# A change to a kernel

A Trainium2 kernel in raw Bass. Each change is traced through the code before it is run; then its result is given, and at the end why.

## The inputs

From the reference program:

~~~python
D_MODEL = 1024
BATCH = 1
SEQ = 1024
DEPTH = 1
MLSTM_HEADS = 4
MLSTM_HEAD_DIM = 256
MLSTM_WIDTH = MLSTM_HEADS * MLSTM_HEAD_DIM
MLSTM_CHUNK = 64
CONV_WIDTH = 4
ATTN_GROUPS = ((128, 1), (512, 4), (2048, 16))
N_GROUPS = len(ATTN_GROUPS)
HEADS_PER_GROUP = 4
ATTN_HEAD_DIM = 128
ATTN_HEADS = N_GROUPS * HEADS_PER_GROUP
ATTN_QKV_WIDTH = ATTN_HEADS * ATTN_HEAD_DIM
ATTN_OUT_WIDTH = HEADS_PER_GROUP * ATTN_HEAD_DIM
ROPE_DIM = ATTN_HEAD_DIM // 4
ROPE_THETA = 500000.0
EPS = 1e-6
IN_SPLITS = (MLSTM_WIDTH, MLSTM_WIDTH, MLSTM_WIDTH, MLSTM_WIDTH, MLSTM_HEADS, MLSTM_HEADS,
             ATTN_QKV_WIDTH, ATTN_QKV_WIDTH, ATTN_QKV_WIDTH, ATTN_OUT_WIDTH, D_MODEL, D_MODEL)
IN_WIDTH = sum(IN_SPLITS)
kernel_name = 'hybrid_mlstm_dilated_attn_block'
_drawn_inputs = setup_inputs
def setup_inputs(seed: int = 0) -> dict:
    key = jax.random.key(seed)
    ks = jax.random.split(key, 20)
    f32 = jnp.float32
    def nrm(k, shape, s):
        return jax.random.normal(k, shape, f32) * s
    x = nrm(ks[0], (BATCH, SEQ, D_MODEL), 1.0)
    c = nrm(ks[1], (BATCH, D_MODEL), 1.0)
    positions = (jax.random.randint(ks[2], (BATCH, 1), 0, 1024) + jnp.arange(SEQ)[None, :]).astype(jnp.int32)
    w_ada = nrm(ks[3], (DEPTH, D_MODEL, 3 * D_MODEL), D_MODEL ** -0.5)
    b_ada = nrm(ks[4], (DEPTH, 3 * D_MODEL), 0.02)
    g_norm = 1.0 + nrm(ks[5], (DEPTH, D_MODEL), 0.02)
    w_in = nrm(ks[6], (DEPTH, D_MODEL, IN_WIDTH), D_MODEL ** -0.5)
    b_igate = nrm(ks[7], (DEPTH, MLSTM_HEADS), 0.1)
    b_fgate = 3.0 + 3.0 * jax.random.uniform(ks[8], (DEPTH, MLSTM_HEADS), f32)
    w_conv = nrm(ks[9], (DEPTH, CONV_WIDTH, MLSTM_WIDTH), CONV_WIDTH ** -0.5)
    b_conv = nrm(ks[10], (DEPTH, MLSTM_WIDTH), 0.02)
    w_q_mlstm = nrm(ks[11], (DEPTH, MLSTM_HEADS, MLSTM_HEAD_DIM, MLSTM_HEAD_DIM), MLSTM_HEAD_DIM ** -0.5)
    w_k_mlstm = nrm(ks[12], (DEPTH, MLSTM_HEADS, MLSTM_HEAD_DIM, MLSTM_HEAD_DIM), MLSTM_HEAD_DIM ** -0.5)
    g_mlstm_head = 1.0 + nrm(ks[13], (DEPTH, MLSTM_HEADS, MLSTM_HEAD_DIM), 0.02)
    skip_mlstm = 1.0 + nrm(ks[14], (DEPTH, MLSTM_WIDTH), 0.02)
    w_out_mlstm = nrm(ks[15], (DEPTH, MLSTM_WIDTH, D_MODEL), MLSTM_WIDTH ** -0.5)
    w_out_attn = nrm(ks[16], (DEPTH, ATTN_OUT_WIDTH, D_MODEL), ATTN_OUT_WIDTH ** -0.5)
    w_out = nrm(ks[17], (DEPTH, D_MODEL, D_MODEL), D_MODEL ** -0.5)
    g_final = 1.0 + nrm(ks[18], (D_MODEL,), 0.02)
    return {'x': x, 'c': c, 'positions': positions, 'w_ada': w_ada, 'b_ada': b_ada,
            'g_norm': g_norm, 'w_in': w_in, 'b_igate': b_igate, 'b_fgate': b_fgate,
            'w_conv': w_conv, 'b_conv': b_conv, 'w_q_mlstm': w_q_mlstm, 'w_k_mlstm': w_k_mlstm,
            'g_mlstm_head': g_mlstm_head, 'skip_mlstm': skip_mlstm, 'w_out_mlstm': w_out_mlstm,
            'w_out_attn': w_out_attn, 'w_out': w_out, 'g_final': g_final}
def setup_inputs(seed=0):
    import zlib
    import numpy as np
    out = dict(_drawn_inputs(seed))
    spreads = {}
    factors = {'g_norm': 3.55,
     'b_igate': 64.0,
     'b_conv': 5.349,
     'g_mlstm_head': 64.0,
     'skip_mlstm': 24.437,
     'g_final': 8.685}
    for name, (base, spread) in spreads.items():
        noise = np.random.default_rng([zlib.crc32(name.encode()), seed]).standard_normal(out[name].shape)
        drawn = base * np.exp(spread * noise) if base else spread * noise
        out[name] = __import__('jax').numpy.asarray(drawn.astype(out[name].dtype))
    for name, factor in factors.items():
        out[name] = (out[name] * factor).astype(out[name].dtype)
    return out
~~~

## The kernel

This version passes the check below. Parts that the changes do not touch are left out, as marked.

~~~python
from contextlib import ExitStack
import numpy as np
import concourse.bass as bass
from concourse import mybir
F32, F32R, I32 = mybir.dt.float32, mybir.dt.float32r, mybir.dt.int32
ACT, ALU, AX = mybir.ActivationFunctionType, mybir.AluOpType, mybir.AxisListType
P = 128
D = 1024
S = 1024
KT = D // P
HALF = 512
HEADS, DH = 4, 256
NCH = S // P
# ... lines 14 to 17 left out
NEG = -1e30
SCALE = 128.0 ** -0.5
KSCALE = DH ** -0.5
MAIN = 18
CHUNKS = MAIN + 1
FOLD = 2
MERGE0 = HEADS * CHUNKS
XA, VA, OA, QKV, ZA, ZB = 0, 2, 4, 6, 15, 17
# ... lines 26 to 32 stand in the diff
    return 3 if i == 0 else 1
def chunk(i, n):
    return i * CHUNKS + n + (n >= (3 if i == 0 else FOLD))
def fold_chunk(i):
    return i * CHUNKS + (3 if i == 0 else FOLD)
class Steps:
    def __init__(self, eng, sem, turn=0, per_turn=0):
        self.eng, self.sem, self.base, self.per, self.n = eng, sem, turn * per_turn, per_turn, 0
# ... lines 41 to 56 left out
def build(nc, a, out):
    with ExitStack() as top:
        def sem(name):
            return top.enter_context(nc.semaphore(name))
        def sb(name, shape, dt=F32, ctx=top):
            return ctx.enter_context(nc.sbuf_tensor(name, shape, dt))
        def dram(name, shape):
            return nc.dram_tensor(name, shape, F32, kind="Internal").ap()
        ps = top.enter_context(nc.psum_tensor("banks", [P, 8, HALF], F32))
        acc_d = dram("gate_products", [P, D])
# ... lines 67 to 74 left out
        ident = sb("ident", [P, P])
        zero = sb("zero", [P, 1])
# ... lines 77 to 80 left out
        with ExitStack() as ctx:
            raw_lo = sb("raw_lo", [P, KT, D], F32, ctx)
# ... lines 83 to 102 left out
        w_in, um_out = [[sem(f"{n}{b}") for b in range(2)] for n in ("w_in", "um_out")]
        kept = [sem("kept0"), sem("kept1")]
        tile_in = [sem(f"tile_in{k}") for k in range(KT + HEADS)]
        w_split, pool_s, proj = sem("w_split"), sem("pool_split"), sem("proj")
# ... lines 107 to 112 left out
        def first_weights(sp, q):
            if q >= 2:
                sp.wait_ge(w_split, q + 1)
            sp.dma_start(ring["wraw"][:, q % 2, :], a["w_all"][q]).then_inc(w_in[q % 2], 16)
        stages = [setup(nc, a, sem, ps, locals()), mix(nc, a, sem, ps, locals()), merge(nc, a, sem, ps, locals()), finish(nc, a, out, sem, ps, locals())]
# ... lines 118 to 140 left out
RING = [("wraw", [P, 2, D], F32), ("whi", [P, 2, D], F32R), ("wlo", [P, 2, D], F32R)]
SETTING = [
    ("s_wada", [P, NADA, D], F32),
# ... lines 144 to 146 left out
    ("s_x2_hi", [P, D], F32R), ("s_x2_lo", [P, D], F32R),
    ("s_xnT", [P, KT, S], F32), ("s_crow", [P, 3, D], F32), ("s_sq", [P, D], F32),
# ... lines 149 to 154 left out
MIXING = [
# ... lines 156 to 162 left out
    ("sm", [P, 2, 2, 2 * P], F32), ("pT", [P, 2, 2, P], F32), ("nm", [P, 2, 2], F32), ("acc", [P, D], F32), ("part", [P, HALF], F32),
# ... lines 164 to 169 left out
FINISHING = [
    ("m_hi", [P, 2, KT, P], F32R), ("m_lo", [P, 2, KT, P], F32R),
    ("gate", [P, D], F32), ("gf", [P, D], F32),
    ("bg", [P, D], F32), ("ones", [P, P], F32), ("x_rows", [P, 2, D], F32), ("y", [P, 2, D], F32), ("yg", [P, 2, D], F32),
    ("junk", [P, D], F32), ("row_stats", [P, 2, 7], F32),
]
def setup(nc, a, sem, ps, T):
    ident, zero, one, band, diag = T["ident"], T["zero"], T["one"], T["band"], T["diag"]
# ... lines 178 to 181 left out
    wraw, whi, wlo = (T["ring"][n] for n in ("wraw", "whi", "wlo"))
    tile_in, w_in, w_split, pool_s, proj = (T[n] for n in ("tile_in", "w_in", "w_split", "pool_s", "proj"))
    small_in, pos_in, g_ready, x2_split = (T[n] for n in ("small_in", "pos_in", "g_ready", "x2_split"))
    wada, gw_raw, gw_hi, gw_lo, gn, bc, ms, xs, _, x2_hi, x2_lo, xnT, crow, sq = T["setting"].values()
    c_in, gw_in = sem("c_in"), sem("gw_in")
    ada_in = [sem(f"ada_in{j}") for j in range(NADA)]
    ada_used, gw_split, consts, setup_s = sem("ada_used"), sem("gw_split"), T["consts"], sem("pool_setup")
    c_sig, c_silu, x_warm, x_sq, x_var, x_root, x_norm, x_turned, x_kept = \
        (sem(n) for n in ("c_sig", "c_silu", "x_warm", "x_sq", "x_var", "x_root", "x_norm", "x_turned", "x_kept"))
    ms_ready, h_full, h_high, h_low, x2_high, dve_s = (sem(n) for n in ("ms_ready", "h_full", "h_high", "h_low", "x2_high", "dve_setup"))
# ... lines 192 to 206 stand in the diff
            sp.dma_start(wada[:, j % NADA, :], a["w_ada_cols"][j]).then_inc(ada_in[j % NADA], 16)
            if j in (6, 8):
                T["first_weights"](sp, j // 2 - 1)
    def gpsimd(pool):
        nc.gpsimd.memset(zero[:], 0.0).then_inc(setup_s, 1)
        nc.gpsimd.memset(ident[:], 0.0).then_inc(setup_s, 1)
        nc.gpsimd.memset(band[:], 0.0).then_inc(setup_s, 1)
# ... lines 214 to 218 left out
        nc.gpsimd.affine_select(out=ident[:], in_=ident[:], compare_op=ALU.not_equal, fill=1.0, base=0,
# ... lines 220 to 222 left out
        nc.gpsimd.affine_select(out=band[:, P:], in_=band[:, P:], compare_op=ALU.is_ge, fill=NEG, base=0,
                                pattern=[[-1, P]], channel_multiplier=1).then_inc(consts, 1)
        nc.gpsimd.affine_select(out=diag[:], in_=diag[:], compare_op=ALU.is_ge, fill=NEG, base=0,
                                pattern=[[-1, P]], channel_multiplier=1).then_inc(consts, 1)
        nc.gpsimd.memset(starts[:, 0::P], 0.0).then_inc(consts, 1)
        nc.gpsimd.memset(one[:], 1.0).then_inc(consts, 1)
        pool.wait_ge(consts, 6)
# ... lines 230 to 247 stand in the diff
            act.sem_inc(T["kept"][b], 1)
        A = nc.scalar.activation
        act.dma_start(gn[:], a["g_cols"]).then_inc(small_in, 16)
        act.dma_start(bc[:], a["b_cols"]).then_inc(small_in, 16)
# ... lines 252 to 258 stand in the diff
            A(xs[:, 2, 4 * b:4 * b + 4], xs[:, 1, 4 * b:4 * b + 4], ACT.Abs_reciprocal_sqrt).then_inc(x_root, 1)
        def square(t):
            act.wait_ge(tile_in[t], 16)
            if t > BY_ACT[0]:
                act.wait_ge(x_sq, t - BY_ACT[0])
            A(sq[:], x_raw[:, t, :], ACT.Square, accum_out=xs[:, 0, t:t + 1]).then_inc(x_sq, 1)
        def keep_turned(t):
            act.wait_ge(x_turned, t + 1)
            for h in range(2):
                A(xnT[:, 4 * h:4 * h + 4, t * P:(t + 1) * P], ps[:, turn_bank(t) + h, :].rearrange("p (k c) -> p k c", k=4),
                  ACT.Copy).then_inc(x_kept, 1)
        def high(k, part):
            act.wait_ge(ms_ready, k + 1)
            A(h_hi[:, k, part], xnT[:, k, part], ACT.Identity, scale=ms[:, 0, k:k + 1], bias=ms[:, 1, k:k + 1]).then_inc(h_high, 1)
        act.wait_ge(consts, 7)
# ... lines 274 to 290 stand in the diff
        for k in range(KT):
            high(k, slice(0, S) if k else slice(HALF, S))
            act.wait_ge(h_high, k + 2)
            A(xnT[:, k, :], xnT[:, k, :], ACT.Identity, scale=ms[:, 0, k:k + 1], bias=ms[:, 1, k:k + 1]).then_inc(h_full, 1)
        act.wait_ge(w_in[0], 32)
        A(x2_hi[:], wraw[:, 0, :], ACT.Copy).then_inc(x2_high, 1)
    def vector(dve):
        step = Steps(dve, dve_s)
# ... lines 299 to 306 stand in the diff
            var, r, w = xs[:, 1, part], xs[:, 2, part], xs[:, 4, part]
            dve.wait_ge(x_sq, sum(t < 4 * b + 4 for t in BY_ACT))
            v.tensor_scalar(var, xs[:, 0, part], 1.0 / D, EPS, ALU.mult, ALU.add).then_inc(x_var, 1)
            dve.wait_ge(x_root, b + 1)
            for out in (xs[:, 3, part], xs[:, 5, part]):
                step(v.scalar_tensor_tensor(w, r, -0.5, r, ALU.mult, ALU.mult))
                step(v.tensor_tensor(w, w, var, ALU.mult))
                step(v.scalar_tensor_tensor(out, w, 1.5, r, ALU.add, ALU.mult))
                r = out
            for t in range(4 * b, 4 * b + 4):
                v.tensor_scalar(x_raw[:, t, :], x_raw[:, t, :], xs[:, 5, t:t + 1], None, ALU.mult).then_inc(x_norm, 1)
        def modulation(k):
            for j in (2, 1):
# ... lines 320 to 323 left out
                v.tensor_tensor_reduce(crow[:, 2, :], wada[:, n % NADA, :], crow[:, 1, :], 1.0,
                                       bc[:, (j - 1) * KT + k:(j - 1) * KT + k + 1], ALU.mult, ALU.add, ms[:, j, k:k + 1])\
                    .then_inc(ada_used, 1)
            dve.wait_ge(ada_used, 2 * k + 2)
            v.scalar_tensor_tensor(ms[:, 0, k:k + 1], ms[:, 2, k:k + 1], 1.0, gn[:, k:k + 1], ALU.add, ALU.mult).then_inc(ms_ready, 1)
        def square(t):
            dve.wait_ge(tile_in[t], 16)
            step(v.tensor_tensor_reduce(crow[:, 2, :], x_raw[:, t, :], x_raw[:, t, :], 1.0, 0.0, ALU.mult, ALU.add, xs[:, 0, t:t + 1]))
        for b in range(2):
            for t in BY_DVE:
# ... lines 334 to 340 stand in the diff
            if k + 1 < KT:
                modulation(k + 1)
            dve.wait_ge(h_full, k + 1)
            v.tensor_tensor(h_lo[:, k, :], xnT[:, k, :], h_hi[:, k, :].bitcast(F32), ALU.subtract).then_inc(h_low, 1)
        dve.wait_ge(x2_high, 1)
# ... lines 346 to 365 stand in the diff
            for d in range(KT):
                mm = t_.transpose(ps[:, turn_bank(t) + d // 4, (d % 4) * P:(d % 4 + 1) * P], x_raw[:, t, d * P:(d + 1) * P],
                                  ident[:])
            mm.then_inc(x_turned, 1)
        for k in range(KT):
            cols = slice(k * P, (k + 1) * P)
            parts = ((whi[:, 0, cols], wlo[:, 0, cols], ps[:, 0:2, :]), (whi[:, 1, cols], wlo[:, 1, cols], ps[:, 6:8, :]),
                     (gw_hi[:, k, :], gw_lo[:, k, :], ps[0:64, 4:6, :]))
            def by_high(j, h):
                w_hi, w_lo, to = parts[j]
                hi = h_hi[:, k, h * HALF:(h + 1) * HALF]
# ... lines 377 to 390 stand in the diff
                pe.wait_ge(h_high, k + 2)
                for j in range(3):
                    for h in range(2):
                        by_high(j, h)
            pe.wait_ge(h_low, k + 1)
            for j, (w_hi, w_lo, to) in enumerate(parts):
                for h in range(2):
                    mm = t_.matmul(to[:, h, :], w_hi, h_lo[:, k, h * HALF:(h + 1) * HALF], start=False, stop=(k == KT - 1))
                    if k == KT - 1:
                        mm.then_inc(g_ready if j == 2 else proj, 1)
    return {"sync": sync, "gpsimd": gpsimd, "tensor": tensor, "scalar": scalar, "vector": vector}
def three_pass(t_, out, w_hi, w_lo, x_hi, x_lo, first, last):
    t_.matmul(out, w_hi, x_hi, start=first, stop=False)
    t_.matmul(out, w_hi, x_lo, start=False, stop=False)
    return t_.matmul(out, w_lo, x_hi, start=False, stop=last)
def mix(nc, a, sem, ps, T):
    ident, zero, band, diag, h_hi, h_lo = (T[n] for n in ("ident", "zero", "band", "diag", "h_hi", "h_lo"))
    rows_d, r1_d, wi_d, stat_d, coef_d, um_d, ua_d = (T[n] for n in ("rows_d", "r1_d", "wi_d", "stat_d", "coef_d", "um_d", "ua_d"))
    w_in, um_out, kept, w_split, pool_s, proj = (T[n] for n in ("w_in", "um_out", "kept", "w_split", "pool_s", "proj"))
    out_used, masked, p_kept, pv_kept, ua_done, ua_out = (T[n] for n in ("out_used", "masked", "p_kept", "pv_kept", "ua_done", "ua_out"))
    wraw, whi, wlo, qa, num1 = (T["kept_on"][n] for n in ("wraw", "whi", "wlo", "qa", "num1"))
# ... lines 412 to 420 left out
    M0, M1, M2, A0, A1, A2 = (ps[:, b, :] for b in range(2, 8))
# ... lines 422 to 452 left out
    def sync(sp):
        def load(q):
            sp.wait_ge(w_split, q + 1)
            sp.dma_start(wraw[:, q % 2, :], a["w_all"][q]).then_inc(w_in[q % 2], 16)
        def turn_gates():
# ... lines 458 to 463 left out
            sp.dma_start(dec[:].rearrange("p h c -> p (h c)"),
                         wi_d.rearrange("(o h) c -> o (h c)", o=1).broadcast_to([P, HEADS * NCH])).then_inc(dec_in, 16)
        def load_gate(j):
            if j:
                sp.wait_ge(acc_used, j)
            sp.dma_start(part[:], a["w_ada_gate"][j // 2 * P:(j // 2 + 1) * P, j % 2 * HALF:(j % 2 + 1) * HALF]).then_inc(acc_in, 16)
# ... lines 470 to 479 left out
        def spread_weights(i):
            sp.wait_ge(coef_out, i * 16 + 16)
            for g in range(GROUPS):
                if g == 2:
                    sp.wait_ge(pv_kept, i * 12 + 13)
                sp.dma_start(cb[g], coef_d[g:g + 1, :].broadcast_to([P, S])).then_inc(cb_in[g], 16)
# ... lines 486 to 491 left out
        for i in range(HEADS):
            for p in range(CHUNKS):
# ... lines 494 to 500 left out
                if p == (3 if i else 5):
                    sp.dma_start(ew_flat, r1_d[i:i + 1, :].broadcast_to([P, S])).then_inc(e_in, 16)
# ... lines 503 to 513 left out
    def gpsimd(pool):
        pool.wait_ge(x2_split, 1)
        pool.sem_inc(w_split, 1)
        for i in range(HEADS):
            for p in range(3 if i == 0 else 0, CHUNKS + (2 if i == HEADS - 1 else 0)):
# ... lines 519 to 521 left out
                nc.gpsimd.tensor_tensor(wlo[:, hi, :], wraw[:, q % 2, :], whi[:, hi, :].bitcast(F32), ALU.subtract).then_inc(w_split, 1)
    def blocks(g, tile):
        return 2 if (g == 0 and tile > 0) or (g == 1 and tile % 2 == 1) else 1
    def tensor(pe):
        t_ = nc.tensor
        for i in range(0, HEADS):
            def project(n, h):
                pe.wait_ge(w_split, chunk(i, n) + 3)
                pe.wait_ge(kept[h], i * MAIN + n + 1)
                for k in range(KT):
                    mm = three_pass(t_, ps[:, h, :], whi[:, n % 2, k * P:(k + 1) * P], wlo[:, n % 2, k * P:(k + 1) * P],
                                    h_hi[:, k, h * HALF:(h + 1) * HALF], h_lo[:, k, h * HALF:(h + 1) * HALF],
                                    k == 0, k == KT - 1)
                mm.then_inc(proj, 1)
# ... lines 536 to 538 left out
            def project_tokens(n, h):
                pe.wait_ge(w_split, chunk(i, n) + 3)
                w_hi, w_lo = (x2_hi[:], x2_lo[:]) if (i, n) == (0, VA) else (whi[:, n % 2, :], wlo[:, n % 2, :])
# ... lines 542 to 555 left out
                for c in range(4 * h, 4 * h + 4):
                    to = ps[:, TOKEN_BANKS[n // 2 * 2][c // 2], (c % 2) * DH:(c % 2 + 1) * DH]
                    for j in range(KT // 2):
                        k = n % 2 * (KT // 2) + j
                        w = slice(j * DH, (j + 1) * DH)
                        mm = three_pass(t_, to, h_hi[:, k, c * P:(c + 1) * P], h_lo[:, k, c * P:(c + 1) * P],
                                        w_hi[:, w], w_lo[:, w], j == 0, j == KT // 2 - 1)
                mm.then_inc(proj, 1)
            def fold_weights():
                pe.wait_ge(w_split, fold_chunk(i) + 3)
                pe.wait_ge(p_kept, i * 12 + 1)
                pe.wait_ge(pv_kept, i * 12 + 1)
                w_hi, w_lo = (w[:, 0, :].rearrange("p (j e d) -> p j e d", j=2, e=2) for w in (whi, wlo))
                for d in range(2):
                    for e in range(2):
                        cols = slice(d * P, (d + 1) * P)
                        mm = three_pass(t_, A1[:, d * DH:(d + 1) * DH], w_hi[:, 0, e, cols], w_lo[:, 0, e, cols],
                                        w_hi[:, 1, e, :], w_lo[:, 1, e, :], e == 0, e == 1)
                mm.then_inc(proj, 2)
            def head_q():
# ... lines 576 to 579 left out
                for j in range(4):
                    pe.wait_ge(qk_kept, i * 4 + j + 1)
                    e, h = j // 2, j % 2
                    for d in range(2):
                        tok = slice(h * HALF, (h + 1) * HALF)
                        mm = three_pass(t_, (M0, M1)[h], fold[:, 0, d, e * P:(e + 1) * P], fold[:, 1, d, e * P:(e + 1) * P],
                                        xc_hi[:, d, tok], xc_lo[:, d, tok], d == 0, d == 1)
                    mm.then_inc(qk_out, 1)
            def scores_and_keys(c):
# ... lines 589 to 592 left out
                for d in range(2):
                    t_.matmul(M0[:, 0:P], xc[:, d, cs], qm[:, d, cs], start=(d == 0), stop=(d == 1))
                for d in range(2):
                    mm = t_.transpose(M0[:, P + d * P:P + (d + 1) * P], xc[:, d, cs], ident[:])
                mm.then_inc(sk_out, 1)
            def numerator(c):
# ... lines 599 to 603 left out
                mm = t_.matmul(M1[:, 0:DH + 1], sw[:, c % 2, :], v1[:, c, 0:DH + 1], start=True, stop=True)
                for d in range(2) if c else ():
                    mm = t_.matmul(M2[:, 0:DH + 1], qm[:, d, c * P:(c + 1) * P], cst[:, d, :], start=(d == 0), stop=(d == 1))
                mm.then_inc(num_out, 1)
            def state_update(c):
                pe.wait_ge(num_kept, i * 8 + c + 2)
                for d in range(2):
                    mm = t_.matmul((M1, M2)[d][:, 0:DH + 1], kw[:, c % 2, d * P:(d + 1) * P], v1[:, c, 0:DH + 1],
                                   start=True, stop=True)
                mm.then_inc(upd_out, 1)
            def turn_output():
                pe.wait_ge(normed, i + 2)
                for j in range(4):
                    if j == 3:
                        pe.wait_ge(out_used, i * 4 + 5)
                    for c in range(4):
                        mm = t_.transpose((M0, M1, M2, M0)[j][:, c * P:(c + 1) * P],
                                          og[:, 4 * (j % 2) + c, (j // 2) * P:(j // 2 + 1) * P], ident[:])
                    mm.then_inc(out_turned, 1)
            def turn_values(g):
# ... lines 624 to 626 left out
                for j in range(2):
                    for c in range(4):
                        k = 4 * j + c
                        mm = t_.transpose((A1, A2)[j][:, c * P:(c + 1) * P], tn[g % 2][:, k * P:(k + 1) * P], ident[:])
                    mm.then_inc(v_turned, 1)
            def attend(g, x):
                if x == 0:
                    turn_values(g)
                if x < 4:
                    pe.wait_ge(roped, i * 6 + 2 * g + 2)
                    pe.wait_ge(masked, i * 24 + 8 * g + 2 * x + 1)
                    for u in range(2):
                        t, b = 2 * x + u, blocks(g, 2 * x + u)
                        mm = t_.matmul(A0[:, u * 2 * P:u * 2 * P + b * P], qa[:, g % 2, 0, t * P:(t + 1) * P],
                                       qa[:, g % 2, 1, (t + 1 - b) * P:(t + 1) * P], start=True, stop=True)
                    mm.then_inc(score_out, 1)
                if x >= 2:
# ... lines 644 to 646 left out
                    for u in range(2):
                        t, b = 2 * (x - 2) + u, blocks(g, 2 * (x - 2) + u)
                        for j in range(b):
                            mm = t_.matmul(A2[:, u * P:(u + 1) * P], vt[:, t + 1 - b + j, :], pT[:, u, j, :],
                                           start=(j == 0), stop=(j == b - 1))
                    mm.then_inc(pv_out, 1)
                if 1 <= x <= 4:
# ... lines 654 to 656 left out
                    for u in range(2):
                        for j in range(blocks(g, 2 * (x - 1) + u)):
                            mm = t_.transpose(A1[:, (2 * u + j) * P:(2 * u + j + 1) * P],
                                              sm[:, (x - 1) % 2, u, j * P:(j + 1) * P], ident[:])
                    mm.then_inc(p_turned, 1)
            for n in range(2 if i == 0 else 0, MAIN):
# ... lines 663 to 667 left out
                if n == 6 and i == 0:
                    pe.wait_ge(gr_in, 16)
                    t_.transpose(M2[:, 0:P], gr[:], ident[:]).then_inc(hc_turned, 1)
# ... lines 671 to 686 left out
    def scalar(act):
        A = nc.scalar.activation
        act.sem_inc(qk_kept, 2)
        act.sem_inc(pv_kept, 1)
        for i in range(0, HEADS):
            def keep(n, h):
                act.wait_ge(proj, product_done(i, n, h))
                src, fn = ps[:, h if (i, n) != (0, 1) else 6 + h, :], ACT.Copy
                tok = slice(h * HALF, (h + 1) * HALF)
# ... lines 696 to 701 left out
                elif n < QKV:
# ... lines 703 to 705 left out
                    src = ps[:, b:b + 2, :].rearrange("p b (c e) -> p (b c) e", e=DH)
                    dst = tn[h].rearrange("p (c e) -> p c e", e=DH) if n % 2 else (v1, og)[n // OA][:, 4 * h:4 * h + 4, 0:DH]
                elif n < ZA:
                    g, j = (n - QKV) // 3, (n - QKV) % 3
                    dst = stored(tn[g % 2] if j == 2 else qa[:, g % 2, j, :], g, h * HALF, HALF)
# ... lines 711 to 720 left out
            def weights_high(q, to, free):
                act.wait_ge(proj, free)
                act.wait_ge(w_in[q % 2], (q // 2 + 1) * 16)
                A(whi[:, to, :], wraw[:, q % 2, :], ACT.Copy).then_inc(w_high, 1)
# ... lines 725 to 730 left out
            def gate_rows():
                act.wait_ge(gate_read, 1)
                act.wait_ge(small_in, 64)
                A(rows[:, 2, :], ps[32:32 + HEADS, 4:6, :], ACT.Abs, bias=gb[32:32 + HEADS, 1:2]).then_inc(gate_abs, 1)
                A(rows[:, 0, :], ps[0:HEADS, 4:6, :], ACT.Identity, bias=gb[0:HEADS, 0:1]).then_inc(gate_abs, 1)
# ... lines 736 to 747 left out
            def o_sigmoid(h):
                act.wait_ge(summed, i * 4 + h + 3)
                part = og[:, 4 * h:4 * h + 4, :]
                A(part, part, ACT.Sigmoid).then_inc(o_sig, 1)
            def z_sigmoid(n):
# ... lines 753 to 756 left out
                A((tn[1], tn[0], tn[1])[n - ZA], (cv[:], sg[:], szb)[n - ZA], ACT.Sigmoid).then_inc(z_sig, 1)
            def conv_sigmoid(q):
# ... lines 759 to 761 left out
                A(sg[:], cv[:], ACT.Sigmoid).then_inc(conv_sig, 1)
            def xc_high(q):
                act.wait_ge(xc_done, i * 2 + q + 1)
                A(xc_hi[:, q, :], xc[:, q, :], ACT.Copy).then_inc(xc_high_done, 1)
            def fold_high():
                act.wait_ge(proj, fold_done(i))
                A(fold[:, 0].rearrange("p d e -> p (d e)"), A1, ACT.Copy, scale=KSCALE).then_inc(fold_split, 1)
            def head_keep():
                act.wait_ge(ua_done, i + 1)
                for j in range(4):
                    e, h = j // 2, j % 2
                    act.wait_ge(qk_out, i * 4 + j + 1)
                    A(qm[:, e, h * HALF:(h + 1) * HALF], (M0, M1)[h], ACT.Copy).then_inc(qk_kept, 1)
            def head_decays():
                act.wait_ge(hc_turned, 1)
                turned = M2[:, 0:P].rearrange("p (h q c) -> p h q c", h=HEADS, q=4)
                A(hc[:, :, 0, :], turned[:, :, 0, :], ACT.Copy).then_inc(hc_done, 1)
# ... lines 779 to 787 left out
            def inter(c):
# ... lines 789 to 792 left out
                if c:
                    A(hin[:], M2[:, 0:DH + 1], ACT.Copy, scale=hc[:, i, 1, c:c + 1]).then_inc(inter_kept, 1)
# ... lines 795 to 801 left out
            def attend(g, x):
                if x >= 2:
# ... lines 804 to 807 left out
                    A(num[g][:, 2 * P * s:2 * P * (s + 1)], A2[:, 0:2 * P], ACT.Copy).then_inc(pv_kept, 1)
# ... lines 809 to 878 left out
    def vector(dve):
# ... lines 880 to 883 left out
        v.tensor_scalar(row(3), ps[32:32 + HEADS, 4:6, :], gb[32:32 + HEADS, 1:2], 0.0, ALU.add, ALU.min).then_inc(gate_read, 1)
# ... lines 885 to 890 left out
        def gate_sums():
# ... lines 892 to 894 left out
            step(v.tensor_tensor(row(3), row(3), row(2), ALU.subtract))
            step(v.tensor_tensor_scan(row(5), starts[:], row(3), 0.0, ALU.mult, ALU.add))
            step(v.tensor_tensor_scan(row(2), row(3), row(0), 0.0, ALU.add, ALU.max))
            step(v.tensor_tensor(row(4), row(5), row(2), ALU.subtract))
            step(v.tensor_copy(mprev[:, 1:NCH], row(2)[:, P - 1:S - P:P]))
            step(v.tensor_tensor(by_chunk(1), by_chunk(4), mprev[:].unsqueeze(2).broadcast_to([HEADS, NCH, P]), ALU.add))
            v.tensor_copy(wlast[:], row(1)[:, P - 1::P]).then_inc(rows_ready, 1)
            v.tensor_scalar(row(2), row(2), -1.0, None, ALU.mult).then_inc(rows_ready, 1)
            v.tensor_tensor(row(0), row(0), row(5), ALU.subtract).then_inc(rows_ready, 1)
            dve.wait_ge(rows_ready, 3)
            v.tensor_tensor(by_chunk(3), by_chunk(0), by_chunk(4)[:, :, P - 1:P].broadcast_to([HEADS, NCH, P]), ALU.add)\
                .then_inc(rows_ready, 1)
        def rope_angles():
# ... lines 908 to 911 left out
            step(v.tensor_scalar(kk, ang, 1.0 / (2 * PI), 12582912.0, ALU.mult, ALU.add))
            step(v.tensor_scalar(kk, kk, 12582912.0, None, ALU.subtract))
# ... lines 914 to 916 left out
            for c in (c1, c2, c3):
                step(v.scalar_tensor_tensor(ang, kk, -c, ang, ALU.mult, ALU.add))
            v.tensor_scalar(tmp, ang, 3.1415925, -3.1415925, ALU.min, ALU.max).then_inc(rope_arg, 1)
        def gate_part(j):
            k, to = j // 2, acc[:, j % 2 * HALF:(j % 2 + 1) * HALF]
            dve.wait_ge(acc_in, 16 * (j + 1))
            if k:
                dve.wait_ge(acc_used, j - 1)
                v.scalar_tensor_tensor(to, part[:], cc[:, 1, k:k + 1], to, ALU.mult, ALU.add).then_inc(acc_used, 1)
# ... lines 926 to 928 left out
        for i in range(0, HEADS):
# ... lines 930 to 933 left out
            def conv(q):
# ... lines 935 to 938 left out
                step(v.tensor_scalar(cv[:], x[:, 3:3 + S], hp[:, q, 3:4], hp[:, q, 4:5], ALU.mult, ALU.add))
# ... lines 940 to 948 left out
            def xc_low(q):
                dve.wait_ge(xc_high_done, i * 2 + q + 1)
                v.tensor_tensor(xc_lo[:, q, :], xc[:, q, :], xc_hi[:, q, :].bitcast(F32), ALU.subtract).then_inc(xc_split, 1)
            def fold_low():
                dve.wait_ge(fold_split, i * 2 + 1)
                v.scalar_tensor_tensor(fold[:, 1].rearrange("p d e -> p (d e)"), A1, KSCALE,
                                       fold[:, 0].rearrange("p d e -> p (d e)").bitcast(F32), ALU.mult, ALU.subtract).then_inc(fold_split, 1)
            def intra_args():
                dve.wait_ge(e_in, (i + 1) * 16)
                v.tensor_tensor(ew[:], ew[:], band[:, 0:P].unsqueeze(1).broadcast_to([P, NCH, P]), ALU.add).then_inc(e_arg, 1)
            def add_half(n, h):
                dve.wait_ge(kept[h], i * MAIN + n + 2)
                part = (v1, og)[n // OA][:, 4 * h:4 * h + 4, 0:DH]
                v.tensor_tensor(part, part, tn[h].rearrange("p (c e) -> p c e", e=DH), ALU.add).then_inc(summed, 1)
            def rope(n):
# ... lines 964 to 974 left out
                v.tensor_tensor(x, x, rot, ALU.add).then_inc(roped, 1)
# ... lines 976 to 982 left out
            def head_out(c):
                if c == 0:
                    dve.wait_ge(o_sig, i * 2 + 2)
                if c:
                    dve.wait_ge(inter_kept, i * 7 + c)
                    dve.wait_ge(gated, i * 8 + c)
                    v.tensor_tensor(hnb[:], M1[:, 0:DH + 1], hin[:], ALU.add).then_inc(num_kept, 1)
# ... lines 990 to 999 left out
            def state(c):
                dve.wait_ge(upd_out, i * 7 + c + 1)
                for d in range(2):
                    v.scalar_tensor_tensor(cst[:, d, :], cst[:, d, :], dec[:, i, c:c + 1], (M1, M2)[d][:, 0:DH + 1],
                                           ALU.mult, ALU.add).then_inc(state_done, 1)
            def head_norm():
                dve.wait_ge(squares, i * 8 + 8)
                v.tensor_scalar(vr[:, 1, :], vr[:, 0, :], 1.0 / DH, EPS, ALU.mult, ALU.add).then_inc(var_done, 1)
# ... lines 1008 to 1014 left out
                v.tensor_tensor(og[:], og[:], vr[:, 5, :].unsqueeze(2).broadcast_to([P, NCH, DH]), ALU.mult).then_inc(normed, 1)
            def head_scaled():
                for j in range(4):
# ... lines 1018 to 1020 left out
                    v.scalar_tensor_tensor(part, (M0, M1, M2, M0)[j], hp[:, q, 6:7], part, ALU.mult, ALU.add).then_inc(out_used, 1)
# ... lines 1022 to 1031 left out
            def attend(g, x):
# ... lines 1033 to 1036 left out
                if x < 4:
                    dve.wait_ge(score_out, i * 12 + 4 * g + x + 1)
                    v.tensor_copy(small[:, 3:4], zero[:])
                    for u in range(2):
                        t, b = 2 * x + u, blocks(g, 2 * x + u)
                        mask = diag[:] if g == 2 else band[:, (2 - b) * P:2 * P]
                        v.tensor_tensor_reduce(sm[:, x % 2, u, 0:b * P], A0[:, u * 2 * P:u * 2 * P + b * P], mask, SCALE, -3e38,
                                               ALU.add, ALU.max, st[:, g, t, 0:1]).then_inc(masked, 1)
# ... lines 1045 to 1056 left out
            def weigh_groups():
# ... lines 1058 to 1062 left out
                v.tensor_tensor(ex, mx, top.unsqueeze(1).broadcast_to([P, GROUPS, NCH]), ALU.subtract).then_inc(ct_arg, 1)
# ... lines 1064 to 1068 left out
                v.tensor_tensor(wt, ex, cw[:, 3, 2, :].unsqueeze(1).broadcast_to([P, GROUPS, NCH]), ALU.mult).then_inc(cw_done, 1)
# ... lines 1070 to 1141 left out
def merge(nc, a, sem, ps, T):
    h_hi, h_lo, um_d, ua_d, mg_d, zero = (T[n] for n in ("h_hi", "h_lo", "um_d", "ua_d", "mg_d", "zero"))
    w_in, um_out, kept, tile_in, w_split, pool_s, proj = (T[n] for n in ("w_in", "um_out", "kept", "tile_in", "w_split", "pool_s", "proj"))
# ... lines 1145 to 1147 left out
    raw, whi, wlo, qa, mg = (T["kept_on"][n] for n in ("wraw", "whi", "wlo", "qa", "num1"))
# ... lines 1149 to 1156 left out
    def sync(sp):
        ahead = a["w_all"][Q0 + 5:Q0 + 29].rearrange("(t j) p c -> t j p c", j=8)
        def load(l):
            sp.wait_ge(w_split, Q0 + l + 1)
            sp.dma_start(raw[:, l % 2, 0:width(l)], a["w_all"][Q0 + l, :, 0:width(l)]).then_inc(w_in[l % 2], 16)
# ... lines 1162 to 1172 left out
        for t in range(0, KT // 2 - 1):
            for l in range(5, 13):
                sp.wait_ge(w_split, t * 8 + (Q0 + l + 1))
                sp.dma_start(raw[:, l % 2, 0:width(l)], ahead[bass.ds(t, 1), l - 5, :, 0:width(l)].rearrange("o p c -> (o p) c"))\
                  .then_inc(w_in[l % 2], 16)
# ... lines 1178 to 1183 left out
    def gpsimd(pool):
        def split(l, at):
            n = width(l)
            pool.wait_ge(proj, 2 * at + (PROJ0 - 2))
            pool.wait_ge(w_in[l % 2], 8 * at + (8 * (Q0 - l % 2) + 16))
            nc.gpsimd.tensor_tensor(whi[:, l % 2, 0:n], raw[:, l % 2, 0:n], zero[:].broadcast_to([P, n]), ALU.add).then_inc(pool_s, 1)
            pool.wait_ge(pool_s, at + 1)
            nc.gpsimd.tensor_tensor(wlo[:, l % 2, 0:n], raw[:, l % 2, 0:n], whi[:, l % 2, 0:n].bitcast(F32), ALU.subtract)\
              .then_inc(w_split, 1)
# ... lines 1193 to 1199 left out
    def tensor(pe):
        def product(l, at, j, bank_free, k0, kn, x_hi, x_lo, x_done=None):
            pe.wait_ge(w_split, at + (SPLIT0 + 1))
            for h in range(2):
                bank_free(h)
                for k in range(kn):
                    if x_done is not None and h == 0:
                        pe.wait_ge(x_done, k0 + k + 1)
                    mm = three_pass(nc.tensor, ps[:, 2 * j + h, :], whi[:, l % 2, k * P:(k + 1) * P], wlo[:, l % 2, k * P:(k + 1) * P],
                                    x_hi[:, k0 + k, h * HALF:(h + 1) * HALF], x_lo[:, k0 + k, h * HALF:(h + 1) * HALF],
                                    k == 0, k == kn - 1)
                mm.then_inc(proj, 1)
# ... lines 1212 to 1239 left out
    def scalar(act):
        A = nc.scalar.activation
        def sigmoids(m, b, j, at):
            for h in range(2):
                act.wait_ge(proj, 2 * at + (PROJ0 + h + 1))
                A(qa[:, b, j, h * HALF:(h + 1) * HALF], ps[:, 2 * j + h, :], ACT.Sigmoid).then_inc(sig_done, 1)
        def split_high(ks):
            for k in ks:
# ... lines 1248 to 1250 left out
                A(b_hi[:, k, :], b_raw[:, k, :], ACT.Copy).then_inc(b_hi_done, 1)
# ... lines 1252 to 1261 left out
        for k in range(KT):
# ... lines 1263 to 1266 left out
            A(h_hi[:, k, :], raw_lo[:, k, :], ACT.Copy).then_inc(w_hi_done, 1)
        act.wait_ge(merged_half, 4 * KT + 4)
        act.dma_start(mg_d[KT - 1], mg[:]).then_inc(mg_out, 16)
    def vector(dve):
        v = nc.vector
        def merge_tile(m, b, at):
            for h in range(2):
# ... lines 1274 to 1279 left out
                v.tensor_tensor(mg[:, tok], sa, ps[:, 4 + h, :], ALU.mult).then_inc(dve_s, 1)
                v.tensor_tensor(sc, sc, ps[:, 6 + h, :], ALU.mult).then_inc(merged_half, 1)
                dve.wait_ge(dve_s, 2 * m + (h + 1))
                dve.wait_ge(merged_half, 4 * m + (2 * h + 5))
                v.tensor_tensor(mg[:, tok], mg[:, tok], sc, ALU.add).then_inc(merged_half, 1)
        def w_out_low(ks):
            for k in ks:
                dve.wait_ge(w_hi_done, k + 1)
                v.tensor_tensor(h_lo[:, k, :], raw_lo[:, k, :], h_hi[:, k, :].bitcast(F32), ALU.subtract).then_inc(w_lo_done, 1)
        dve.sem_inc(merged_half, 4)
        dve.sem_inc(T["added"], 4)
        for k in range(KB):
            dve.wait_ge(b_hi_done, k + 1)
            v.tensor_tensor(b_lo[:, k, :], b_raw[:, k, :], b_hi[:, k, :].bitcast(F32), ALU.subtract).then_inc(b_lo_done, 1)
# ... lines 1294 to 1301 left out
def finish(nc, a, out, sem, ps, T):
    mg_d, acc_d, w_hi, w_lo, zero = (T[n] for n in ("mg_d", "acc_d", "h_hi", "h_lo", "zero"))
# ... lines 1304 to 1317 left out
    def sync(sp):
# ... lines 1319 to 1323 left out
        sp.dma_start(bg[:], a["b_gate"].broadcast_to([P, D])).then_inc(row_in, 16)
        sp.dma_start(gf[:], a["g_final"].broadcast_to([P, D])).then_inc(row_in, 16)
        for t in range(0, NCH // 2):
            for b in range(2):
                rows = slice((t * 2 + b) * P, (t * 2 + b + 1) * P)
                sp.wait_ge(y_left, t * 2 + b + 1)
                sp.dma_start(out[rows, 0:HALF], y[:, b, 0:HALF]).then_inc(y_out[b], 16)
# ... lines 1331 to 1362 left out
    def tensor(pe):
# ... lines 1364 to 1366 left out
        for h in range(2):
            mm = nc.tensor.matmul(ps[:, 2 + h, :], ones[:], gate[:, h * HALF:(h + 1) * HALF], start=True, stop=True)
        mm.then_inc(gate_out, 1)
        for t in range(0, NCH // 2):
            for b in range(2):
# ... lines 1372 to 1375 left out
                for h in range(2):
                    for k in range(KT):
# ... lines 1378 to 1380 left out
                        mm = three_pass(nc.tensor, ps[:, 2 * b + h, :], m_hi[:, b, k, :], m_lo[:, b, k, :], w_hi[:, k, cols],
# ... lines 1382 to 1384 left out
        A = nc.scalar.activation
# ... lines 1386 to 1436 left out
def kernel(**inputs):
# ... lines 1438 to 1440 left out
    w_in = x["w_in"][0]
# ... lines 1442 to 1503 left out
~~~

## The check

Each version is built for the chip and then run in the instruction-level simulator with its race detector on. The run must end, and the outputs must be finite and agree with the reference within bounds. A version can fail by a data race, a semaphore race, a deadlock, NaN or inf, wrong values, a read of memory that it has not written, or a refusal by the build. The simulator fills memory that was never written with NaN and refuses most reads of bytes that still belong to an earlier tile. The race detector takes semaphore waits and drains, with what follows from them, as order. Queue order serves between TensorE's matmuls and transposes, except in the row-tile case below; on another engine it does not order a compute instruction's write after an earlier compute instruction's read, whatever the distance. It also counts as data races, when nothing orders them, two engines on one PSUM bank and 32-partition quadrant, reads included; two matmuls from different row tiles of one tiling mode into one bank and quadrant; and two Pool instructions in which different Q7 cores both read or both write the same 16 partitions, the cores being counted from each operand's start partition. A wait on an engine's compute instruction covers its earlier compute instructions. Most reads of SBUF or PSUM bytes last written under another tensor's name are refused, padding included.

## Change 1, to the kernel above

~~~diff
--- before.py
+++ after.py
@@ -26,7 +26,7 @@
 TOKEN_BANKS = {VA: (2, 3, 4, 5), OA: (0, 1, 6, 7)}
 AHEAD = 4
 NADA = 5
-BY_DVE = (0, 1, 6, 7)
+BY_DVE = (0, 1, 7)
 BY_ACT = tuple(t for t in range(NCH) if t not in BY_DVE)
 PI = float(np.pi)
 def turned_in(i):
@@ -192,15 +192,15 @@
     def turn_bank(t):
         return 2 + 2 * (t % 3)
     def sync(sp):
-        sp.dma_start(crow[:, 0, :], a["c_row"].broadcast_to([P, D])).then_inc(c_in, 16)
+        sp.dma_start(crow[0:1, 0, :], a["c_row"]).then_inc(c_in, 16)
         sp.dma_start(cc[:, 0, :], a["c_cols"]).then_inc(c_in, 16)
         T["first_weights"](sp, 0)
+        T["first_weights"](sp, 1)
+        sp.dma_start(gw_raw[:], a["w_gates"].rearrange("p (k c) -> p k c", k=KT)).then_inc(gw_in, 16)
         for t in range(NCH):
             sp.dma_start(x_raw[:, t, :], a["x"][t * P:(t + 1) * P, :]).then_inc(tile_in[t], 16)
         for j in range(2 * KT):
             if j == 2:
-                T["first_weights"](sp, 1)
-                sp.dma_start(gw_raw[:], a["w_gates"].rearrange("p (k c) -> p k c", k=KT)).then_inc(gw_in, 16)
                 sp.dma_start(m["hpa"][:], a["head_params"]).then_inc(T["hp_in"], 16)
             if j >= NADA:
                 sp.wait_ge(ada_used, j - NADA + 1)
@@ -230,18 +230,10 @@
         nc.gpsimd.memset(diag[64:128, 0:64], NEG).then_inc(consts, 1)
         pool.wait_ge(consts, 7)
         pool.sem_inc(w_split, 2)
-        def weights(q):
-            pool.wait_ge(w_in[q], 16)
-            nc.gpsimd.tensor_tensor(whi[:, q, :], wraw[:, q, :], zero[:].broadcast_to([P, D]), ALU.add).then_inc(pool_s, 1)
+        for q in range(2):
             pool.wait_ge(pool_s, q + 1)
             nc.gpsimd.tensor_tensor(wlo[:, q, :], wraw[:, q, :], whi[:, q, :].bitcast(F32), ALU.subtract).then_inc(w_split, 1)
-        weights(0)
-        pool.wait_ge(x_norm, NCH)
-        pool.wait_ge(pool_s, 2)
-        nc.gpsimd.tensor_tensor(wlo[:, 1, :], wraw[:, 1, :], whi[:, 1, :].bitcast(F32), ALU.subtract).then_inc(w_split, 1)
-        pool.wait_ge(gw_in, 16)
-        nc.gpsimd.tensor_tensor(gw_hi[:], gw_raw[:], zero[:].unsqueeze(2).broadcast_to([P, KT, 64]), ALU.add).then_inc(gw_split, 1)
-        pool.wait_ge(gw_split, 1)
+        pool.wait_ge(pool_s, 3)
         nc.gpsimd.tensor_tensor(gw_lo[:], gw_raw[:], gw_hi[:].bitcast(F32), ALU.subtract).then_inc(gw_split, 1)
     def scalar(act):
         for b in range(2):
@@ -252,7 +244,7 @@
         act.dma_start(gb[:], a["gate_bias"]).then_inc(small_in, 16)
         act.dma_start(rc[:], a["rope_const"]).then_inc(small_in, 16)
         act.wait_ge(c_in, 32)
-        A(crow[:, 1, :], crow[:, 0, :], ACT.Sigmoid).then_inc(c_sig, 1)
+        A(crow[0:1, 1, :], crow[0:1, 0, :], ACT.Sigmoid).then_inc(c_sig, 1)
         A(cc[:, 1, :], cc[:, 0, :], ACT.Sigmoid).then_inc(c_sig, 1)
         def root(b):
             act.wait_ge(x_var, b + 1)
@@ -274,17 +266,20 @@
         A(xs[:, 2, 7:8], one[:], ACT.Abs_reciprocal_sqrt).then_inc(x_warm, 1)
         act.wait_ge(x_warm, 1)
         act.dma_start(m["szb"][0:ROPE, :].bitcast(I32), a["positions"].partition_broadcast(ROPE)).then_inc(pos_in, 16)
+        for q in range(2):
+            act.wait_ge(w_in[q], 16)
+            A(whi[:, q, :], wraw[:, q, :], ACT.Copy).then_inc(pool_s, 1)
+        act.wait_ge(gw_in, 16)
+        A(gw_hi[:], gw_raw[:], ACT.Copy).then_inc(pool_s, 1)
         for t in BY_ACT:
             square(t)
             if t == NCH // 2 - 1:
                 root(0)
+        act.wait_ge(c_silu, 4)
+        A(crow[:, 1, :], ps[:, 0:2, :].rearrange("p b c -> p (b c)"), ACT.Copy).then_inc(c_silu, 1)
         for t in range(NCH):
-            if t == NCH // 2 - 1:
+            if t == 2:
                 root(1)
-            if t == NCH // 2:
-                act.wait_ge(w_split, 3)
-                act.wait_ge(w_in[1], 16)
-                A(whi[:, 1, :], wraw[:, 1, :], ACT.Copy).then_inc(pool_s, 1)
             keep_turned(t)
         act.wait_ge(x_kept, 2 * NCH)
         high(0, slice(0, HALF))
@@ -299,8 +294,9 @@
         v = nc.vector
         for s, n in ((T["ua_done"], 1), (T["out_used"], 4), (T["masked"], 1)):
             dve.sem_inc(s, n)
+        v.memset(xnT[0:1, 0, 0:P], 1.0).then_inc(c_silu, 1)
         dve.wait_ge(c_sig, 2)
-        v.tensor_tensor(crow[:, 1, :], crow[:, 0, :], crow[:, 1, :], ALU.mult).then_inc(c_silu, 1)
+        v.tensor_tensor(crow[0:1, 1, :], crow[0:1, 0, :], crow[0:1, 1, :], ALU.mult).then_inc(c_silu, 1)
         v.tensor_tensor(cc[:, 1, :], cc[:, 0, :], cc[:, 1, :], ALU.mult).then_inc(c_silu, 1)
         def normalise(b):
             part = slice(4 * b, 4 * b + 4)
@@ -334,7 +330,7 @@
                 if t // 4 == b:
                     square(t)
             normalise(b)
-        dve.wait_ge(c_silu, 2)
+        dve.wait_ge(c_silu, 5)
         dve.wait_ge(small_in, 64)
         modulation(0)
         for k in range(KT):
@@ -346,20 +342,25 @@
         v.tensor_tensor(x2_lo[:], wraw[:, 0, :], x2_hi[:].bitcast(F32), ALU.subtract).then_inc(x2_split, 1)
     def tensor(pe):
         t_ = nc.tensor
-        def keep_busy(n):
+        def keep_busy(n, b):
             for _ in range(n):
-                t_.transpose(ps[:, 0, 0:P], ident[:], ident[:])
+                t_.transpose(ps[:, b, 0:P], ident[:], ident[:])
         pe.sem_inc(proj, 4)
         pe.wait_ge(consts, 1)
-        keep_busy(8)
+        keep_busy(8, 7)
+        pe.wait_ge(c_silu, 3)
+        for h in range(2):
+            mm = t_.matmul(ps[:, h, :], xnT[0:1, 0, 0:P], crow[0:1, 1, h * HALF:(h + 1) * HALF], start=True, stop=True)
+        mm.then_inc(c_silu, 1)
         for t in range(NCH // 2):
             pe.wait_ge(tile_in[t], 16)
-            keep_busy(8)
+            keep_busy(8, 7)
         for t in range(NCH):
             if t == NCH // 2:
+                pe.wait_ge(c_silu, 5)
                 for late in range(NCH // 2, NCH):
                     pe.wait_ge(tile_in[late], 16)
-                    keep_busy(4)
+                    keep_busy(4, 0)
             pe.wait_ge(x_norm, t + 1)
             if t >= 3:
                 pe.wait_ge(x_kept, 2 * t - 4)
@@ -377,14 +378,18 @@
                 t_.matmul(to[:, h, :], w_hi, hi, start=(k == 0), stop=False)
                 t_.matmul(to[:, h, :], w_lo, hi, start=False, stop=False)
             if k == 0:
+                for t in range(5, NCH):
+                    pe.wait_ge(x_kept, 2 * t + 2)
+                    keep_busy(4, 0)
+                pe.wait_ge(ms_ready, 1)
+                keep_busy(4, 0)
                 pe.wait_ge(w_split, 3)
                 pe.wait_ge(h_high, 1)
                 by_high(0, 0)
                 pe.wait_ge(h_high, 2)
                 by_high(0, 1)
-                pe.wait_ge(x_kept, 2 * NCH)
                 for j in (1, 2):
-                    pe.wait_ge(*((w_split, 4), (gw_split, 2))[j - 1])
+                    pe.wait_ge(*((w_split, 4), (gw_split, 1))[j - 1])
                     for h in range(2):
                         by_high(j, h)
             else:
~~~

### Trace

1. Hunks in order.
 - `BY_DVE = (0, 1, 7)`, so `BY_ACT` becomes (2,3,4,5,6).
 - SP loads only row 0 of `crow[:, 0]`. Weights 1 and `gw_raw` move ahead of the x tiles.
 - Pool loses its `whi`/`gw_hi` writes and the waits on `w_in`, `x_norm` and `gw_in`. It now waits `pool_s` 1, 2, 3 and writes `wlo` 0, `wlo` 1 and `gw_lo`.
 - ACT takes the sigmoid on one row, then `whi` 0, `whi` 1 and `gw_hi`, each incrementing `pool_s`. It copies banks 0 and 1 to `crow[:, 1]`, and `root(1)` moves to t=2.
 - DVE sets `xnT[0:1, 0, 0:P]` to 1.0, computes a one-row silu, and waits `c_silu` 5.
 - PE gives `keep_busy` a bank argument (7 or 0), runs a K=1 matmul into banks 0 and 1, adds waits on `x_kept` and `ms_ready`, and waits `gw_split` 1.

2. `BY_ACT` counts. Squares wait `x_sq` at `t - 2`: 1 for t=3, 2 for t=4, 4 for t=6. DVE waits `sum(t < 4*b+4)`, which is 2 for b=0 and 5 for b=1. `x_sq` ends at 5. `root(0)` fires at t=3, which is in the tuple. Tile 7 is squared by DVE in its b=1 trip. In-place normalisation of tiles 2 to 6 follows their ACT reads through those same `x_sq` waits.

3. `c_silu`. DVE adds 3 (memset and two products), the second matmul adds the 4th, and the ACT copy adds the 5th. PE waits 3, ACT waits 4, and DVE and PE wait 5. Each wait needs every increment issued so far, so no choice of increments can meet one early.

4. Are the broadcast operands written and legal? `xnT[0:1, 0, 0:P]` is [1,128] and `crow[0:1, 1, half]` is [1,512], both F32 in SBUF on partition 0. The output is [128,512], one full bank. The product is 1.0 times silu. ACT's sigmoid reads row 0 only, which the DMA wrote, behind `act.wait_ge(c_in, 32)`. ACT's overwrite of `crow[:, 1]` follows PE's read by `wait_ge(c_silu, 4)`. `keep_turned(0)` overwrites the ones later in the same ACT stream, after that wait.

5. PSUM. Before the turns, `keep_busy(8, 7)` writes bank 7, which no other engine reads yet. Tile 2 is the first to use banks 6 and 7, written by PE as well. `keep_busy(4, 0)` first comes after `pe.wait_ge(c_silu, 5)`, so ACT has left bank 0. In k=0 the added loop waits `x_kept` 12, 14, 16. The last value equals the removed `2 * NCH`, so banks 4 to 7 are free before parts 1 and 2. `by_high(0, h)` starts banks 0 and 1 with `start=True`.

6. Deadlock? ACT waits `w_in` 0, `w_in` 1 and `gw_in`, all loaded before the tiles without a blocking wait. `root(1)` at t=2 needs `x_var` 2. Before it come turns 0 and 1, which need only `x_norm` 2 from `normalise(0)`. PE at t=4 needs `c_silu` 5, which ACT raises before any `keep_turned`. `ms_ready` 1 needs DVE `modulation(0)`, which needs `c_silu` 5 and loads only. The chain is acyclic.

7. Setup splits. Pool's reads of `wraw` and `gw_raw` are covered through ACT: ACT waits the DMA, then raises `pool_s`. `w_split` goes 2, 3, 4. SP's reload of `wraw[:, 0]` waits `w_split` 3, after both readers. PE's `gw_split` 1 means `gw_lo` is done, and behind it `gw_hi`. The setup stage closes.

8. `pool_s` outlives setup, so its total matters. Before: Pool `weights(0)` +1 and ACT `whi[:, 1]` +1, total 2. After: `whi` 0, `whi` 1 and `gw_hi`, total 3. Formerly `gw_hi` incremented `gw_split`. Does a later stage count on 2?

9. In `merge`, Pool's `split(l, at)` writes `whi[:, l % 2]` with `.then_inc(pool_s, 1)`, then `pool.wait_ge(pool_s, at + 1)`, then reads that `whi` for `wlo`. Where `at` equals `l`, `w_in` is awaited at `8*at + 8*(Q0 - l%2) + 16`, and `(q//2+1)*16` with q = Q0 + l gives the same number for even Q0.

10. Which `l` comes first? In `mix`, Pool runs `p` to `CHUNKS + 2` on the last head. Those two extra trips are q = 76 and 77, which are `MERGE0` and `MERGE0 + 1`, so l = 0 and 1. There the printed `whi` writer is ACT `weights_high`, which increments `w_high` and not `pool_s`. Merge therefore begins at l=2 and waits for 3. With the old base 2, its own increment makes 3, which is exact. That fits the missing constant in `at + 1`, where neighbouring waits carry `PROJ0` and `SPLIT0`.

11. With base 3: at l=2, `wait_ge(pool_s, 3)` is already true before the `whi` addition ends. At l=3 the count before its addition is 3+1=4 and the wait is 4, again already met. A middle trip `at`=12 waits 13 with 3+10=13 beforehand. Every wait is satisfied by the previous split at best.

12. Does anything else order the pair? The waits on `proj` and `w_in` precede both instructions. The pair is a Pool write of `whi` followed by a Pool read of the same bytes, without a completion wait. The Trainium skill's GPSIMD reference says completion gates only what waits on the semaphore and does not hold back the next Pool instruction. Its stale-read warning concerns different cores, and here the partitions match. The check, however, takes order from waits and drains, with queue order serving only TensorE. The pair is unordered there.

13. The `split` call lines, Q0's value, and any reset of `pool_s` between stages are left out. A base of 2 is the only one fitting the printed counts in the passing version, and no printed line adjusts it.

14. Weighing: setup is sound on its own, including the riskiest new access, the PSUM copy into `crow`, closed by `act.wait_ge(c_silu, 4)`. The extra `pool_s` increment makes each merge split wait one too low, so `wlo` reads `whi` unordered with its write. No wait cycle arises, and the order fault should be reported before any value comparison. The forecast is a data race at Pool's first merge split.

Verdict before the run: it fails with a data race (chance of passing: 10 in 100).

### Result

The version failed with a data race.

~~~text
RaceCondition: Single-core race (core 0)
READ(whi) without proper synchronization with prior op WRITE(whi) which is Pool instruction #98, but this READ is only synchronized with Pool instructions through #96.
Prior Instruction I-714 :  PL TensorTensor wait:S[w_in0]>=640 out=[dt.float32r@whi_set:[[2048, 128], [1, 1024]]] in=[dt.float32@wraw_set:[[2048, 128], [1, 1024]], dt.float32@zero_set:[[1, 128], [0, 1024]]] op=AluOpType.add  update:S[pool_split]++1
Current Instruction I-716 :  PL TensorTensor wait:S[pool_split]>=3 out=[dt.float32r@wlo_set:[[2048, 128], [1, 1024]]] in=[dt.float32@wraw_set:[[2048, 128], [1, 1024]], dt.float32@whi_set:[[2048, 128], [1, 1024]]] op=AluOpType.subtract  update:S[w_split]++1
~~~

## Trying a fix

Steps 8 to 11 found it: I-716 waits `pool_split` for 3, which setup's third increment already supplies, so write #98 is uncovered; `w_in0` at 640 gives l=2, Q0=76. Setup must total 2 again; counting `gw_hi` on `gw_split` leaves merge's waits untouched.

~~~diff
--- before.py
+++ after.py
@@ -234,5 +234,5 @@
             pool.wait_ge(pool_s, q + 1)
             nc.gpsimd.tensor_tensor(wlo[:, q, :], wraw[:, q, :], whi[:, q, :].bitcast(F32), ALU.subtract).then_inc(w_split, 1)
-        pool.wait_ge(pool_s, 3)
+        pool.wait_ge(gw_split, 1)
         nc.gpsimd.tensor_tensor(gw_lo[:], gw_raw[:], gw_hi[:].bitcast(F32), ALU.subtract).then_inc(gw_split, 1)
     def scalar(act):
@@ -271,5 +271,5 @@
             A(whi[:, q, :], wraw[:, q, :], ACT.Copy).then_inc(pool_s, 1)
         act.wait_ge(gw_in, 16)
-        A(gw_hi[:], gw_raw[:], ACT.Copy).then_inc(pool_s, 1)
+        A(gw_hi[:], gw_raw[:], ACT.Copy).then_inc(gw_split, 1)
         for t in BY_ACT:
             square(t)
@@ -390,5 +390,5 @@
                 by_high(0, 1)
                 for j in (1, 2):
-                    pe.wait_ge(*((w_split, 4), (gw_split, 1))[j - 1])
+                    pe.wait_ge(*((w_split, 4), (gw_split, 2))[j - 1])
                     for h in range(2):
                         by_high(j, h)
~~~

`pool_s` leaves setup at 2, so each merge wait for `at + 1` again needs its own `whi` addition. `gw_split` rises to 1 by ACT and to 2 by Pool after waiting for 1, so PE's wait for 2 covers both halves and no increment comes early. No space or wait cycle is added. What remains is a fault in a later stage, or in the values, that the race hid; that looks unlikely. Chance of passing: 91 in 100.

The patched version passed the check.

The run confirms that the race is gone and that no later one was hidden by it; the patched version was not run on a chip. The patch cures the fault: each merge read again waits for its own `whi` write. It takes back only the count of `gw_hi` on `pool_s`. "Setup must total 2 again" is too strong: raising the printed `at + 1` in `split` to `at + 2` is another place to mend, untried here and good only if no left-out line waits on `pool_s`.

## Why change 1 failed

The deciding rule is the checker's: only waits and drains order instructions outside TensorE, so a Pool read needs a drain, or a wait that cannot pass before the Pool write, or a later Pool compute instruction, has completed. Before the change, setup left the count one short of the first split's `at + 1`, and the `whi` addition's own increment supplied the last one.

Harm on a chip is unclear (not run): the Trainium skill's GPSIMD page says completion does not hold back the next Pool instruction, but its stale-read case has different cores, and here both use the same partitions.

The trace in hindsight. The forecast was right, and steps 8 and 10 decided it. Step 6 is false in "needs `c_silu` 5 and loads only": `modulation(0)` also follows `normalise(1)` on DVE, which waits `x_sq` 5 and `x_root` 2, and it waits its own `ada_used` 2. Its "need only `x_norm` 2" is false too: on PE, turns 0 and 1 also stand behind the waits for `c_silu` 3 and the first four `tile_in`. No cycle results. Step 11's last sentence is exact only from l=3; at l=2 setup's three increments already meet the wait. Steps 9, 10 and 13 rest on left-out lines for Q0, the first l and the base; the printed 640 and 3 confirm Q0=76 and at=2. That the patched version passed with setup leaving 2 settles the doubt over a reset.

To carry over. When a change adds, moves or drops an increment on a semaphore that a later stage also counts, recount its total at the stage's end and compare it with every later absolute wait; an extra increment that is not ordered after such a wait, or after the increments it counts, can make it true too early, and a missing one can leave it waiting.
